# A change to a kernel

A Trainium2 kernel in raw Bass. Each change is traced through the code before it is run; then its result is given, and at the end why.

## The inputs

From the reference program:

~~~python
D_MODEL = 1024
BATCH = 1
SEQ = 256
DEPTH = 1
POOL_WINDOWS = (2, 4, 8, 16)
POOL_GROUPS = len(POOL_WINDOWS)
POOL_GROUP_DIM = D_MODEL // 16
POOL_WIDTH = POOL_GROUPS * POOL_GROUP_DIM
ATTN_PATTERNS = ((128, 1), (512, 4), (2048, 16))
N_ATTN_GROUPS = len(ATTN_PATTERNS)
HEAD_DIM = 64
HEADS_PER_GROUP = 4
N_ATTN_HEADS = N_ATTN_GROUPS * HEADS_PER_GROUP
ATTN_WIDTH = N_ATTN_HEADS * HEAD_DIM
ATTN_OUT_WIDTH = HEADS_PER_GROUP * HEAD_DIM
ROPE_THETA = 10000.0
BLOCK = 128
N_BRANCHES = 2
IN_WIDTH = POOL_WIDTH + 3 * ATTN_WIDTH + N_BRANCHES * D_MODEL
D_FF = ((8 * D_MODEL // 3 + 255) // 256) * 256
N_MOD = 9
EPS = 1e-6
DEPTH_2 = 2
GRID_W = 64
CTX_LEN = 256
N_MIXERS = 2
D_FF_2 = 2816
GMLP_D_FF = 6 * D_MODEL
GMLP_HALF = GMLP_D_FF // 2
CHUNK = 128
GMLP_GROUPS = 8
HEAD_DIM_2 = 128
N_HEADS = D_MODEL // HEAD_DIM_2
N_KV_HEADS = 2
Q_DIM = N_HEADS * HEAD_DIM_2
KV_DIM = N_KV_HEADS * HEAD_DIM_2
Q_BLOCK = 128
LN_EPS = 1e-5
RMS_EPS = 1e-6
N_B = DEPTH_2 // 2
def setup_inputs(seed=0):
    out = dict(first_inputs(seed))
    for name, value in second_inputs(seed + 1).items():
        if name != "x":
            out[name + "_2"] = value
    return out
def setup_inputs(seed=0):
    import zlib
    import numpy as np
    out = dict(_drawn_inputs(seed))
    spreads = {}
    factors = {'b_ada': 3.361,
     'g_norm_ffn1': 6.599,
     'g_norm_mix': 6.662,
     'pool_scale': 3.71,
     'g_norm_ffn2': 7.457,
     'ctx_2': 4.598,
     'b_mod_2': 3.425,
     'gmlp_ln_g_2': 8.0,
     'gmlp_ln_b_2': 8.0,
     'gmlp_b_s_2': 8.0,
     'attn_q_norm_2': 8.0,
     'attn_k_norm_2': 8.0}
    for name, (base, spread) in spreads.items():
        noise = np.random.default_rng([zlib.crc32(name.encode()), seed]).standard_normal(out[name].shape)
        drawn = base * np.exp(spread * noise) if base else spread * noise
        out[name] = __import__('jax').numpy.asarray(drawn.astype(out[name].dtype))
    for name, factor in factors.items():
        out[name] = (out[name] * factor).astype(out[name].dtype)
    return out
~~~

## The kernel

This version passes the check below. Parts that the changes do not touch are left out, as marked.

~~~python
import math
from contextlib import ExitStack
from dataclasses import dataclass
import numpy as np
import concourse.bass as bass
from concourse import mybir
F32 = mybir.dt.float32
F32R = mybir.dt.float32r
I32 = mybir.dt.int32
ALU = mybir.AluOpType
ACT = mybir.ActivationFunctionType
AX = mybir.AxisListType
P = 128
D = 1024
KT = D // P
S = 256
FT = 22
FS = 4
CT = 24
ALPHA = 4.0 ** 0.25
NEG = -1.0e30
SLABS = [[0, 1]] + [list(range(i, i + FS)) for i in range(2, FT, FS)]
ALONE = 3
PAIRS = [[i, i + 1] for i in range(0, SLABS[ALONE][0], 2)]
CSLABS = [list(range(i, i + FS)) for i in range(0, CT, FS)]
LAT, CTX, BOTH = (0, S), (S, 2 * S), (0, 2 * S)
INV2PI = float(np.float32(1.0 / (2.0 * math.pi)))
MAGIC = 12582912.0
PI_PARTS = (6.28125, float(np.float32(2.0 * math.pi - 6.28125)),
            2.0 * math.pi - 6.28125 - float(np.float32(2.0 * math.pi - 6.28125)))
LIM = 3.1415925
VECS = {}
# ... lines 33 to 38 left out
NV = _n
RING = 4
LEAD = 3
BEHIND = 2
FOLDED = 6
EARLY = 6
def halves(r):
    return range(r[0] // S, r[1] // S)
def half_of(h):
    return (h * S, h * S + S)
def slots_of(slabs, base=0, width=FS):
    return {f: base + (n % 2) * width + i for n, slab in enumerate(slabs) for i, f in enumerate(slab)}
SECTIONS = ([(0, n, 0) for n in (1, 0, 2, 4, 3)] + [(1, n, 1) for n in (1, 0, 2)]
            + [(0, n, 0) for n in (5, 6, 7, 8)] + [(1, n, 0) for n in (1, 0, 2)]
            + [(1, n, 2) for n in range(3, 9)] + [(2, n, 2) for n in range(5)] + [(2, n, 0) for n in range(5, 9)])
EARLIER = 21
def section(group, sec, whose):
    if group == 0:
        return ("ma", sec, [(0, 0)], "ba")
    both = [(1, 2 * group - 1), (2, 2 * group)]
    return (f"mm{group - 1}", sec, both[whose:whose + 1] if whose < 2 else both, f"bm{group - 1}")
PIECES = [section(*o) for o in SECTIONS]
def piece_of(which, sec):
    group, half = (which + 1) // 2, (which + 1) % 2 if which else 0
    return min(i for i, o in enumerate(SECTIONS) if o == (group, sec, half) or o == (group, sec, 2))
def mod_key(which, sec):
    p = piece_of(which, sec)
    return (16 * p + 15, [w for _, w in PIECES[p][2]].index(which))
def mod_slot(m):
    return m % 16 if m < 32 else 16 + m % 4
U_FROM = {"w1": ("n1", None), "wpqk": ("nm", None), "wv": ("nm", None), "wg": ("nm", None), "w2": ("n2", None),
# ... lines 70 to 94 left out
class Plan:
# ... lines 96 to 117 left out
    def put(self, what, **fields):
        w = Work(what, len(self.order), **fields)
        self.order.append(w)
        return w
    def bank(self, hold=False):
        while self.turn % 8 in self.held:
            self.turn += 1
        b = self.turn % 8
        self.turn += 1
        self.uses[b] += 1
        if hold:
            self.held.add(b)
        return (b, self.uses[b])
    def two_banks(self):
        while self.turn % 2 or self.turn % 8 in self.held or (self.turn + 1) % 8 in self.held:
            self.turn += 1
        return (self.bank(), self.bank())
    def fetch(self):
        if self.fetched < self.total:
            self.put("fetch", n=self.fetched)
            self.fetched += 1
    def split_next(self):
        n = self.split
        self.split += 1
        while self.fetched <= n:
            self.fetch()
        self.put("split", n=n)
        self.fetch()
    def chunk(self, name, i, lead=LEAD):
        n = len(self.stream)
        self.stream.append((name, i))
        while self.split <= min(n + lead, self.total - 1):
            self.split_next()
        self.background()
        for f in self.late.pop(n, []):
            f()
        return n
    def later(self, k, f):
        self.late.setdefault(len(self.stream) - 1 + k, []).append(f)
    def flush(self):
        while self.late:
            for f in self.late.pop(min(self.late)):
                f()
    def mod_fetch(self, done):
        m = self.mod_loads
        fresh = m < 16 or 32 <= m < 36
        if m >= self.mod_limit or not (fresh or (m - 16 if m < 32 else m - 4) < done):
            return False
        self.put("modload", n=m)
        self.mod_loads += 1
        return True
    def mod_step(self):
        m = self.mods
        if m >= self.mod_limit:
            return
        self.mods += 1
        while self.mod_loads <= m:
            assert self.mod_fetch(m)
        self.put("mod", n=m)
        while self.mod_fetch(m + 1) and self.mod_loads < m + 18:
            pass
    def mod_until(self, which, sec):
        while self.mods < 16 * (piece_of(which, sec) + 1):
            self.mod_step()
    def background(self):
        self.credit += self.rate
        for _ in range(0 if self.norming else 2):
            p = self.mods // 16
            cost = (1.0, 1.6)[len(PIECES[p][2]) - 1] if p < len(PIECES) else 1.0
            if self.credit < cost:
                return
            self.credit -= cost
            self.mod_step()
    def column(self, key, kind, which=0, sec=0):
        if kind != "scaled":
            self.mod_until(which, sec)
        at = len(self.coefs)
        self.coefs[key] = at
        self.put("coef", st=kind, at=at, q=which, f=sec, after=key)
        return key
    def fill(self, n=1):
        for _ in range(n):
            while self.filler and next(self.filler[0], "done") == "done":
                self.filler.pop(0)
    def drain(self, g):
        for _ in g:
            pass
    def tally(self, r, centred, before):
        self.nth_tally += 1
        t = dict(n=self.nth_tally, r=r, centred=centred, bank=self.bank(True), todo=[], first=True, before=before,
                 folds=[])
        self.tallies[r] = t
        return t
    def square(self, t, k, folded=FOLDED):
        j = self.squares
        self.squares += 1
        self.put("square", n=t["n"], k=k, r=t["r"], j=j, after=t["before"](k))
        if k < folded:
            t["folds"].append((k, j))
        else:
            t["todo"].append((k, j))
        if t["folds"] and (k >= folded or len(t["folds"]) > (1 if t["folds"][0][0] else 2)):
            self.fold(t, k >= folded)
        if len(t["todo"]) > BEHIND:
            self.sums(t)
    def fold(self, t, last):
        n = 2 if t["folds"][0][0] == 0 else 1
        (k, j), t["folds"] = t["folds"][n - 1], t["folds"][n:]
        for i in range(j - n + 1, j + 1):
            self.freed[i] = ("folded", (t["n"], k, "q"))
        self.put("fold", n=t["n"], k=k, r=t["r"], j=j, centred=t["centred"], after=t["before"](k))
        if last:
            assert not t["folds"]
            t["todo"].insert(0, (k, None))
    def sums(self, t):
        k, j = t["todo"].pop(0)
        if j is not None:
            self.freed[j] = ("matmul", ("sums", t["n"], k))
        self.put("sums", n=t["n"], k=k, r=t["r"], j=-1 if j is None else j, bank=t["bank"], centred=t["centred"],
                 first=t["first"], final=k == KT - 1)
        t["first"] = False
    def tallied(self, r, eps, fills):
        self.norming = True
        t = self.tallies.pop(r)
        self.fill(min(fills[0], 1))
        while t["todo"]:
            self.sums(t)
        self.put("stat", n=t["n"], r=r, bank=t["bank"], centred=t["centred"], eps=eps)
        self.fill(min(fills[0] - 1, 1))
        self.put("root", n=t["n"], r=r, bank=t["bank"], centred=t["centred"])
        b = t["bank"][0]
        self.held.discard(b)
        if self.turn % 8 == b:
            self.turn += 1
        self.fill(fills[0] - 2)
        return t
    def norm_tiles(self, what, site, t, r, fills, after, **fields):
        for k in range(KT + 1):
            self.put(what, st=site, k=k, n=t["n"], r=r, after=after, **fields)
            if k < KT:
                self.fill(fills[1])
        self.norming = False
    def rms(self, site, which, sec, gain, fills, after, ahead=0):
        if not ahead:
            t = self.tallied(LAT, 1e-6, fills)
        self.column((site, "c"), gain, which, sec + 1)
        for _ in range(ahead):
            self.split_next()
        if ahead:
            t = self.tallied(LAT, 1e-6, fills)
        self.mod_until(which, sec)
        self.norm_tiles("rms", site, t, LAT, fills, after, q=which, f=sec)
    def layer_norm(self, site, l, i, ll, sec, r, keep, fills, after):
        t = self.tallied(r, 1e-5, fills)
        li = 3 * l + i
# ... lines 273 to 278 left out
        self.norm_tiles("ln", site, t, r, fills, after, q=w, f=sec, slab=li)
# ... lines 280 to 287 left out
    def project(self, name, i, st, what, r, **fields):
        n = self.chunk(name, i)
        w = self.put(what, st=st, n=n, r=r, bank=self.bank(), **fields)
        self.used[n] = (w.id, 0)
        return w
    def ffn_in(self, st, f, q, r):
        j = self.pairs
        self.pairs += 1
        self.project(st + "i", f, st, "gate", r, f=f, j=j)
        yield
        self.project(st + "i", FT + f, st, "up", r, f=f, j=j)
        self.hidden(st, f, q, j, r)
    def hidden(self, st, f, q, j, r):
        after = tuple(self.h_free[q, h] for h in halves(r) if (q, h) in self.h_free)
        def high():
            self.put("hhi", st=st, f=f, q=q, j=j, r=r, after=after)
            def low():
                self.put("hlo", st=st, f=f, q=q, j=j, r=r)
                self.lows |= {(st, f, h) for h in halves(r)}
            self.later(1, low)
        self.later(1, high)
    def hidden_by_now(self, st, slab, r):
        while any((st, f, h) not in self.lows for f in slab for h in halves(r)):
            for f in self.late.pop(min(self.late)):
                f()
    def out_tile(self, st, n, slab, at, qs, mm, r, c, norm, final):
        per = 8 // len(slab)
        w = self.put("out", st=st, n=c, slab=at, fs=tuple(slab), qs=tuple(qs), k=mm, at=(mm % per) * len(slab), r=r,
                     bank=self.bank())
        if norm is not None and final:
            for h in halves(r):
                q = half_of(h)
                if q not in self.tallies:
                    self.tally(q, norm, lambda k, st=st, at=at, h=h: ("acc", (st, at, k, h)))
                self.square(self.tallies[q], mm)
        return w
    def outer(self, st, w_out, first, slab, at, qs, r, norm=None):
# ... lines 325 to 354 left out
    def ffn(self, st, w_out, r, gates, norm, slabs=SLABS, base=0, width=FS, early=0, alone=0, at=0):
        firsts = [sum(len(x) for x in slabs[:n]) for n in range(len(slabs))]
        slots = slots_of(slabs, base, width)
        made = []
        def out(n, norm=None):
            if not made:
                made.append(1)
                for g in gates:
                    self.column(*g)
            return self.outer(st, w_out, firsts[n], slabs[n], n + at, [slots[f] for f in slabs[n]],
                              LAT if n < alone else r, norm)
        for n, slab in enumerate(slabs):
            for f in slab:
                if f >= early:
                    yield from self.ffn_in(st, f, slots[f], LAT if n < alone else r)
                    yield
            if n:
                yield from out(n - 1)
            if 0 < n == alone - 1:
                self.rate = 4.0
        n = len(slabs) - 1
        if r is BOTH:
            self.outer_halves(st, w_out, firsts[n], slabs[n], n + at, [slots[f] for f in slabs[n]], norm)
        else:
            yield from out(n, norm)
    def wide(self, name, st, blk, per, tts, what):
        banks = tuple(self.bank(True) for _ in tts)
        for part in range(KT // per):
            c = self.chunk(name, blk * (KT // per) + part)
            w = self.put(what, st=st, n=c, k=part, f=blk, fs=tuple(tts), banks=banks, final=part == KT // per - 1)
            self.used[c] = (w.id, tts[-1])
            if w.final:
                for b in banks:
                    self.held.discard(b[0])
                if what == "gelu_v":
                    self.later(1, lambda: [self.put("v_stats", f=blk, k=tt) for tt in tts])
            yield
    def through(self, st, name, norm):
        for mm in range(KT):
            w = self.project(name, mm, st, "merge", LAT, k=mm)
            if LAT not in self.tallies:
                self.tally(LAT, norm, lambda k: ("acc", (st, 0, k, 0)))
            self.square(self.tallies[LAT], mm)
        for q in range(2 * FS):
            self.h_free[q, 0] = (w.id, 0)
        return w
def schedule(total):
# ... lines 402 to 430 left out
    def context():
        p.column(("nc", "c"), "one", 2, 1)
        p.mod_until(2, 0)
        for k in range(KT):
            p.put("ctxu", st="nc", k=k, r=CTX)
            p.later(4 + k // 2, lambda k=k: p.put("ctxscale", k=k))
            if k % 2:
                yield
        yield from p.ffn("f0", "f0p", CTX, [(("f0", 1), "half", 2, 2)], None, PAIRS, 4, 2)
# ... lines 440 to 447 left out
    def rope_one():
        i = pending.pop(0)
        p.put("rope1", k=i, bank=p.bank())
# ... lines 451 to 505 left out
    p.norm_tiles("fin", "nf", t, LAT, (2, 1), w2_last)
# ... lines 507 to 515 left out
    def last_in(st):
        return max(w.id for w in p.order if w.st == st and w.what in ("up", "gu")), 0
    p.put("closed")
    def gv(blk, tts):
        yield from p.wide("gv", "gv", blk, 2, tts, "gelu_v")
    def gv_ctx():
        for blk in range(2):
            yield from gv(blk, (2, 3))
# ... lines 524 to 535 left out
    def mix():
        c, q, j = mixes.pop(0)
        p.put("mix", f=c, j=j, bank=p.bank())
        p.hidden("go", c, q, j, BOTH)
# ... lines 540 to 569 left out
        def early(r):
            for f in range(EARLY):
                yield from p.ffn_in(st, f, slots_of(SLABS)[f], r)
                yield
# ... lines 574 to 586 left out
    def heads(t_, slot, r):
        p.project("aqk", t_, "aqk", "qk2", r, k=t_, f=slot)
        p.later(2, lambda: p.put("squares2", f=slot, r=r, bank=p.bank()))
    def kv_ctx():
        for t_ in range(2):
            heads(8 + t_, 8 + 2 * t_ + 1, CTX)
            yield
        yield from p.wide("av", "av", 0, 4, (2, 3), "v2")
# ... lines 595 to 602 left out
    def norm_head(slot, i, rope):
        steps = [lambda: p.put("spread", f=slot, k=i),
                 lambda: p.put("headnorm", f=slot, k=i, bank=p.bank())]
        return steps + ([lambda: p.put("rope2", f=slot, k=i, bank=p.bank())] if rope else [])
    def by_chunk(steps):
        steps[0]()
        for i, f in enumerate(steps[1:]):
            p.later(1 + i, f)
# ... lines 611 to 639 left out
        if 2 <= i <= n2 + 1:
            p.put("turn2", k=i - 2, bank=p.bank())
    p.column(("ao", 0), "whole", 3, 5)
    p.through("ao", "ao", True)
    qk_last = max(w.id for w in p.order if w.what == "qk2"), 0
    p.layer_norm("l11", 1, 1, 1, 6, LAT, True, (0, 0), qk_last)
    p.drain(p.ffn("f3", "f3o", LAT, [(("f3", 0), "half", 3, 8)], True))
    p.flush()
    t = p.tallied(LAT, 1e-5, (0, 0))
    for k in range(KT):
        p.put("finish", k=k, n=t["n"], r=LAT)
    assert p.mods == 16 * len(PIECES) and not p.filler
    return p
class Signal:
    def __init__(self, sem, known):
        self.sem, self.known, self.at, self.n = sem, known, {}, 0
    def of(self, key):
        return self.known[key] if self.known else 1
    def tell(self, key):
        self.n += 1
        assert key not in self.at, key
        self.at[key] = self.n
        return self.sem
class Queue:
    def __init__(self, e):
        self.e, self.passed = e, {}
    def wait_ge(self, signal, key):
        self.wait_sem(signal.sem, signal.of(key))
    def wait_sem(self, sem, value):
        if self.passed.get(id(sem), 0) < value:
            self.passed[id(sem)] = value
            self.e.wait_ge(sem, value)
SIGNALS = (
    "matmul",
    "whi", "squared", "mean2", "std", "uhi", "ufull", "rescaled", "gated", "hhi", "cond_on", "table", "pool_x", "qk_x", "v_x",
    "y_hi", "prob1", "turned1", "sigm", "gelu_u", "gelu_vx", "rowsums", "v_root", "v_normed_a", "qk2_x", "qk2_sq", "v2_x",
    "root2", "prob2", "turned2", "o_hi", "last_x",
    "ones_set", "wlo", "modded", "coef", "folded", "var", "rstd", "mrs", "normed", "ulo", "product", "hlo", "acc", "angle", "padded",
    "pooled", "roped1", "mapped", "y_lo", "masked", "weight1", "merged", "m_lo", "v_part", "v_stat", "v_normed", "mixed",
    "sq_sum", "root_inv", "spreads", "head_x", "roped2", "weight2", "o_lo", "final_x")
def build(nc, T, out, plan, known):
    ctx = ExitStack()
    with ctx:
        def sb(name, shape, dt=F32):
            return ctx.enter_context(nc.sbuf_tensor(name, shape, dt))
        def sem(name):
            return ctx.enter_context(nc.semaphore(name))
        raw = sb("raw", [P, RING, 1024])
        whi = sb("whi", [P, RING, 1024], F32R)
        wlo = sb("wlo", [P, RING, 1024], F32R)
        X = sb("X", [P, KT, 512])
# ... lines 691 to 694 left out
        SA = sb("SA", [P, 2, 512])
        GT = sb("GT", [P, 2, 512])
        SQ = sb("SQ", [P, 4, S])
        RS = sb("RS", [P, 2, 2, S])
        NT = sb("NT", [P, 2, 2, S])
        SCR = sb("SCR", [P, 12288])
        GW = sb("GW", [P, 3072])
        V = sb("V", [P, NV])
        M = sb("M", [P, 5 * 72])
        CF = sb("CF", [P, 60 * 8])
        MODS = sb("MODS", [P, 1024])
        ones = sb("ones", [P, P])
        ident = sb("ident", [P, P])
        small = sb("small", [P, 224])
        T2 = sb("T2", [P, P])
        PS = ctx.enter_context(nc.psum_tensor("PS", [P, 8, 512], F32))
# ... lines 711 to 718 left out
        def vec(name, j=0):
            a, _ = VECS[name]
            return V[:, a + j:a + j + 1]
        def vecs(name):
            base = name.rstrip("0123456789") if name[:2] in ("lg", "lb") else name
            a = VECS[base][0] + (8 * int(name[2:]) if base != name else 0)
            return V[:, a:a + 8]
        def cf(key):
            i = plan.coefs[key]
            return CF[:, 8 * i:8 * i + 8]
        def mod(which, sec):
            return M[:, which * 72 + sec * 8:which * 72 + sec * 8 + 8]
        def mod_use(m):
            return m // 16 + 1 if m < 32 else (m - 32) // 4 + 1
        ROWS = [SCR[:, 8192 + 1024 * i:9216 + 1024 * i] for i in range(3)]
        COND = [ROWS[0], ROWS[1], ROWS[2], ROWS[0], ROWS[1]]
        MB = [SCR[:, 512 * i:512 * i + 512] for i in range(16)] + [MODS[:, 0:512], MODS[:, 512:1024],
# ... lines 736 to 739 left out
        CM = SCR[:, 4608:6400]
# ... lines 741 to 744 left out
        PRS = [SCR[:, 6400:7168], GW[:, 0:768], GW[:, 768:1536]]
        PTS = [GW[:, 1536:2304].rearrange("p (t n) -> p t n", n=P), GW[:, 2304:3072].rearrange("p (t n) -> p t n", n=P)]
# ... lines 747 to 750 left out
        PAD = 16
        PD = GW[:, 0:2720].rearrange("p (w t n) -> p w t n", w=5, t=2)
        YP = [(Hh[:, t, S:2 * S], Hl[:, t, S:2 * S]) for t in range(4)]
        SG = [SCR[:, 512 * i:512 * (i + 1)] for i in range(4)]
        VN = SCR[:, :].rearrange("p (t n) -> p t n", t=4)
# ... lines 756 to 765 left out
        def flat_banks(banks):
            b = banks[0][0]
            return PS[:, b:b + 2, :].rearrange("p b n -> p (b n)")
        def head_of(slot):
            if slot < 8:
                return q2[:, slot, :]
            t, h = (slot - 8) // 2, (slot - 8) % 2
            return k2[:, t, h * S:(h + 1) * S]
        def inv_of(slot, n=1):
            return small[:, 40 + 2 * slot:40 + 2 * (slot + n)]
        def find(what, **fields):
            (w,) = [w for w in plan.order if w.what == what and all(
                {"k": w.k, "f": w.f, "st": w.st}[a] == b for a, b in fields.items())]
            return w
        def last_tally(before):
            return max(x.n for x in plan.order[:before] if x.what == "sums" and x.final)
# ... lines 782 to 834 left out
            def claim(bank):
                if bank[1] > 1:
                    name, key = emptied.get((bank[0], bank[1] - 1), ("whi", 0))
                    on.wait_ge(s[name], key)
            def three(o, lh, ll, rh, rl, start, stop):
                e.matmul(o, ll, rh, start=start, stop=False)
                e.matmul(o, lh, rl, start=False, stop=False)
                return e.matmul(o, lh, rh, start=False, stop=stop)
            def weights(n, j):
                c = slice(j * P, (j + 1) * P)
                return whi[:, n % RING, c], wlo[:, n % RING, c]
            def u_ready(st, k, r):
                for h in halves(r):
                    on.wait_ge(s["ulo"], (U_FROM[st][h], k))
# ... lines 849 to 1029 left out
        def scalar(e):
            on = Queue(e)
            def done_with(bank, name, key):
                emptied[bank] = (name, key)
            for w in plan.order:
                lo, hi = w.r
                b = w.bank[0]
                if w.what == "split":
                    on.wait_sem(s_raw[w.n % RING], 16 * (w.n // RING + 1))
                    if w.n >= RING:
                        on.wait_ge(s["matmul"], plan.used[w.n - RING])
                    e.activation(whi[:, w.n % RING, :], raw[:, w.n % RING, :], ACT.Copy).then_inc(s["whi"].tell(w.n), 1)
                elif w.what == "cond":
                    on.wait_sem(s_cond[w.n], 16)
                    e.activation(COND[w.n], COND[w.n], ACT.Silu).then_inc(s["cond_on"].tell(w.n), 1)
                elif w.what == "square":
                    if w.after is None:
                        on.wait_sem(s_x, 16)
                    else:
                        on.wait_ge(s[w.after[0]], w.after[1])
                    if w.j >= 4:
                        name, key = plan.freed[w.j - 4]
                        on.wait_ge(s[name], key)
                    if w.after and w.after[1][0] == "ao":
                        on.wait_ge(s["matmul"], ("sq2", 7))
                    e.activation(SQ[:, w.j % 4, :], X[:, w.k, lo:hi], ACT.Square).then_inc(s["squared"].tell(w.j), 1)
                elif w.what == "stat":
                    h = lo // S
                    last = ("sums", w.n, KT - 1)
                    if w.centred:
                        on.wait_ge(s["matmul"], last)
                        e.activation(RS[:, h, 0, :], PS[:, b, 0:S], ACT.Square, scale=1.0 / D).then_inc(
                            s["mean2"].tell(w.n), 1)
                    on.wait_ge(s["var"], w.n)
                    e.activation(RS[:, h, 0, :], RS[:, h, 0, :], ACT.Sqrt).then_inc(s["std"].tell(w.n), 1)
                elif w.what == "rms" and w.k < KT:
                    on.wait_ge(s["normed"], (w.st, w.k))
                    on.wait_ge(s["modded"], mod_key(w.q, w.f))
                    if w.after:
                        on.wait_ge(s["matmul"], w.after)
                    e.activation(Uh[:, w.k, lo:hi], NT[:, 0, w.k % 2, :], ACT.Identity,
                                 bias=mod(w.q, w.f)[:, w.k:w.k + 1]).then_inc(s["uhi"].tell((w.st, w.k)), 1)
                elif w.what in ("ln", "fin", "ctxu") and w.k < KT:
                    src = X[:, w.k, lo:hi]
                    if w.what == "ctxu":
                        on.wait_sem(s_ctx, 16)
                        g, bias = cf(("nc", "c")), mod(2, 0)
                        on.wait_ge(s["coef"], ("nc", "c"))
                        on.wait_ge(s["modded"], mod_key(2, 0))
                    elif w.what == "fin":
                        g, bias = cf(("nf", "c")), mod(1, 0)
                        on.wait_ge(s["coef"], ("nf", "c"))
                        on.wait_ge(s["modded"], mod_key(1, 0))
                        on.wait_ge(s["normed"], (w.st, w.k - w.k % 2))
                    else:
                        g, bias = cf((w.st, "c")), cf((w.st, "s"))
                        on.wait_ge(s["coef"], (w.st, "s"))
                        on.wait_ge(s["normed"], (w.st, w.k - w.k % 2))
                    g, bias = g[:, w.k:w.k + 1], bias[:, w.k:w.k + 1]
                    if w.after:
                        on.wait_ge(s["matmul"], w.after)
                    e.activation(Uh[:, w.k, lo:hi], src, ACT.Identity, scale=g, bias=bias).then_inc(
                        s["uhi"].tell((w.st, w.k)), 1)
                    if w.k >= 2:
# ... lines 1094 to 1201 left out
                elif w.what == "gu":
                    on.wait_ge(s["matmul"], (w.id, 0))
                    on.wait_ge(s["product"], w.j - 2)
                    e.activation(SA[:, w.j % 2, :], PS[:, b, :], ACT.Gelu).then_inc(s["gelu_u"].tell(w.f), 1)
                    done_with(w.bank, "gelu_u", w.f)
                elif w.what == "qk2":
                    on.wait_ge(s["matmul"], (w.id, 0))
                    on.wait_ge(s["matmul"], last_mix)
                    e.activation(head_of(w.f), PS[:, b, lo:hi], ACT.Copy).then_inc(s["qk2_x"].tell(w.f), 1)
                    on.wait_ge(s["matmul"], ("sums", last_tally(w.id), KT - 1))
                    for x in [x for x in plan.order[:w.id] if x.what == "qk2" and x.f % 4 == w.f % 4][-1:]:
                        on.wait_ge(s["matmul"], ("sq2", x.f))
                    e.activation(SQ[:, w.f % 4, :], PS[:, b, lo:hi], ACT.Square).then_inc(s["qk2_sq"].tell(w.f), 1)
                    done_with(w.bank, "qk2_sq", w.f)
                elif w.what == "v2" and w.final:
# ... lines 1217 to 1221 left out
                elif w.what == "roots":
                    for f in range(w.f, w.f + 4):
                        on.wait_ge(s["sq_sum"], f)
                    e.activation(inv_of(w.f, 4), inv_of(w.f, 4), ACT.Sqrt).then_inc(s["root2"].tell(w.f), 1)
                elif w.what == "score2":
                    sm = small[:, 4 * (w.k % 4):4 * (w.k % 4) + 4]
# ... lines 1228 to 1237 left out
                    e.activation(PT2[:, w.k % 2, :], PS[:, b, :], ACT.Copy).then_inc(s["turned2"].tell(w.k), 1)
                    done_with(w.bank, "turned2", w.k)
                elif w.what == "gather2":
                    h, qt = w.k // 2, w.k % 2
                    on.wait_ge(s["matmul"], ("gather2", w.k))
                    on.wait_ge(s["matmul"], w.after[h])
                    e.activation(Hh[:, h, qt * P:(qt + 1) * P], PS[:, b, 0:P], ACT.Copy).then_inc(s["o_hi"].tell(w.k), 1)
                elif w.what == "finish":
                    x = X[:, w.k, 0:S]
                    on.wait_ge(s["final_x"], (w.k, 1))
                    e.activation(x, x, ACT.Identity, scale=vec("lg", 40 + w.k), bias=vec("lb", 40 + w.k)).then_inc(
                        s["last_x"].tell(w.k), 1)
        def vector(e):
            on = Queue(e)
            def done_with(bank, name, key):
                emptied[bank] = (name, key)
            X_FROM = {"w1": (None, None), "wo": ("w1", None), "w2": ("wo", None), "f0": ("nf", "nc"), "go": ("l00", "c00"),
                      "f1": ("l01", "c01"), "f2": ("l02", "c02"), "ao": ("l10", None), "f3": ("l11", None)}
            def x_before(st, at, k, h):
                if at and (st, at - 1, k, h) in s["acc"].at:
                    on.wait_ge(s["acc"], (st, at - 1, k, h))
                    return
                was = X_FROM[st][h]
                if was is None:
                    on.wait_sem(s_x, 16)
                elif was in ("w1", "wo"):
                    on.wait_ge(s["acc"], (was, 5 if was == "w1" else 0, k, h))
                else:
                    on.wait_ge(s["rescaled"], (was, k))
            def accumulate(st, at, k, r, bank, m):
                for h in halves(r):
                    l, u = half_of(h)
                    on.wait_ge(s["matmul"], m)
                    on.wait_ge(s["coef"], (st, h))
                    x_before(st, at, k, h)
                    e.scalar_tensor_tensor(out=X[:, k, l:u], in0=PS[:, bank[0], l:u], scalar=cf((st, h))[:, k:k + 1],
                                           in1=X[:, k, l:u], op0=ALU.mult, op1=ALU.add).then_inc(
                        s["acc"].tell((st, at, k, h)), 1)
                    done_with(bank, "acc", (st, at, k, h))
            def after_angle(key):
                if key:
                    on.wait_ge(s["angle"], key - 1)
            for w in plan.order:
                lo, hi = w.r
                b = w.bank[0]
                if w.what == "start":
                    e.memset(ones[:, :], 1.0).then_inc(s["ones_set"].tell(0), 1)
                    on.wait_sem(s_vecs, 16)
                elif w.what == "split":
                    on.wait_ge(s["whi"], w.n)
                    e.tensor_tensor(wlo[:, w.n % RING, :], raw[:, w.n % RING, :], whi[:, w.n % RING, :].bitcast(F32),
                                    ALU.subtract).then_inc(s["wlo"].tell(w.n), 1)
                elif w.what == "mod":
                    name, sec, whose, bias = PIECES[w.n // 16]
                    half, j = w.n % 16 // 8, w.n % 8
                    slot = mod_slot(w.n)
                    for a, (who, which) in enumerate(whose):
# ... lines 1295 to 1303 left out
                        e.tensor_tensor_reduce(
                            out=MB[slot] if final else PS[:, 7, :], in0=MB[slot], in1=COND[row][:, 512 * half:512 * half + 512],
                            scale=1.0, scalar=o if half else vec(bias, sec * 8 + j), op0=ALU.mult, op1=ALU.add,
                            accum_out=o).then_inc(s["modded"].tell((w.n, a)), 1)
                elif w.what == "coef":
                    key, kind, o = w.after, w.st, cf(w.after)
                    if kind == "scaled":
                        e.tensor_scalar(o, vecs(w.q), ALPHA, None, ALU.mult).then_inc(s["coef"].tell(key), 1)
                    elif kind in ("half", "whole", "one", "shift"):
                        on.wait_ge(s["modded"], mod_key(w.q, w.f))
                        if kind == "shift":
                            site = key[0]
                            on.wait_ge(s["coef"], (site, "b"))
                            e.tensor_tensor(o, cf((site, "b")), mod(w.q, w.f), ALU.add).then_inc(s["coef"].tell(key), 1)
                        elif kind == "one":
                            e.tensor_scalar(o, mod(w.q, w.f), 1.0, None, ALU.add).then_inc(s["coef"].tell(key), 1)
                        else:
                            e.tensor_scalar(o, mod(w.q, w.f), 0.5 if kind == "half" else 1.0, None,
                                            ALU.mult).then_inc(s["coef"].tell(key), 1)
                    else:
                        on.wait_ge(s["modded"], mod_key(w.q, w.f))
                        e.scalar_tensor_tensor(out=o, in0=mod(w.q, w.f), scalar=1.0, in1=vecs(kind), op0=ALU.add,
                                               op1=ALU.mult).then_inc(s["coef"].tell(key), 1)
                elif w.what == "fold":
                    ax, aq = NT[:, lo // S, 0, :], NT[:, lo // S, 1, :]
                    x0 = X[:, 0, lo:hi] if w.k == 1 else ax
                    q0 = SQ[:, (w.j - 1) % 4, :] if w.k == 1 else aq
                    if w.k > 1:
                        on.wait_ge(s["folded"], (w.n, w.k - 1, "q"))
                    on.wait_ge(s[w.after[0]], w.after[1])
                    if w.centred:
                        e.tensor_tensor(ax, x0, X[:, w.k, lo:hi], ALU.add).then_inc(s["folded"].tell((w.n, w.k, "x")), 1)
                    on.wait_ge(s["squared"], w.j)
                    e.tensor_tensor(aq, q0, SQ[:, w.j % 4, :], ALU.add).then_inc(s["folded"].tell((w.n, w.k, "q")), 1)
                elif w.what == "stat":
                    h = lo // S
                    rs, sq = RS[:, h, 0, :], PS[:, b, S:2 * S]
                    if w.centred:
                        on.wait_ge(s["mean2"], w.n)
                        e.scalar_tensor_tensor(out=rs, in0=sq, scalar=1.0 / D, in1=rs, op0=ALU.mult,
                                               op1=ALU.subtract).then_inc(s["rstd"].tell((w.n, "raw")), 1)
                        on.wait_ge(s["rstd"], (w.n, "raw"))
                        e.tensor_scalar(rs, rs, 0.0, w.eps, ALU.max, ALU.add).then_inc(s["var"].tell(w.n), 1)
                    else:
                        on.wait_ge(s["matmul"], ("sums", w.n, KT - 1))
                        e.tensor_scalar(rs, sq, 1.0 / D, w.eps, ALU.mult, ALU.add).then_inc(s["var"].tell(w.n), 1)
                        done_with(w.bank, "var", w.n)
                elif w.what == "root":
                    h = lo // S
                    rs, mr = RS[:, h, 0, :], RS[:, h, 1, :]
                    on.wait_ge(s["std"], w.n)
                    e.reciprocal(rs, rs).then_inc(s["rstd"].tell(w.n), 1)
                    if w.centred:
                        on.wait_ge(s["rstd"], w.n)
                        e.scalar_tensor_tensor(out=mr, in0=PS[:, b, 0:S], scalar=1.0 / D, in1=rs, op0=ALU.mult,
                                               op1=ALU.mult).then_inc(s["mrs"].tell(w.n), 1)
                        done_with(w.bank, "mrs", w.n)
                elif w.what == "rms":
                    if w.k < KT:
                        on.wait_ge(s["rstd"], w.n)
                        on.wait_ge(s["coef"], (w.st, "c"))
                        if w.k >= 2:
                            on.wait_ge(s["ulo"], (w.st, w.k - 2))
                        e.scalar_tensor_tensor(out=NT[:, 0, w.k % 2, :], in0=X[:, w.k, lo:hi], scalar=cf((w.st, "c"))[:, w.k:w.k + 1],
                                               in1=RS[:, 0, 0, :], op0=ALU.mult, op1=ALU.mult).then_inc(
                            s["normed"].tell((w.st, w.k)), 1)
                    if w.k:
                        k = w.k - 1
                        on.wait_ge(s["uhi"], (w.st, k))
                        e.scalar_tensor_tensor(out=Ul[:, k, lo:hi], in0=NT[:, 0, k % 2, :], scalar=mod(w.q, w.f)[:, k:k + 1],
                                               in1=Uh[:, k, lo:hi].bitcast(F32), op0=ALU.add, op1=ALU.subtract).then_inc(
                            s["ulo"].tell((w.st, k)), 1)
                elif w.what in ("ln", "fin", "ctxu"):
                    h = lo // S
                    if w.what != "ctxu" and w.k < KT and w.k % 2 == 0:
                        x = X[:, w.k:w.k + 2, lo:hi]
                        rs, mr = (RS[:, h, i, :].unsqueeze(1).broadcast_to([P, 2, S]) for i in range(2))
                        if w.what == "fin":
                            on.wait_ge(s["rstd"], w.n)
                            e.tensor_tensor(x, x, rs, ALU.mult).then_inc(s["normed"].tell((w.st, w.k)), 1)
                        else:
                            on.wait_ge(s["mrs"], w.n)
                            e.tensor_tensor(x, x, rs, ALU.mult).then_inc(s["normed"].tell((w.st, w.k, "x")), 1)
                            on.wait_ge(s["normed"], (w.st, w.k, "x"))
                            e.tensor_tensor(x, x, mr, ALU.subtract).then_inc(s["normed"].tell((w.st, w.k)), 1)
                    low = w.k if w.what == "ctxu" else w.k - 1
                    if low >= 0 and w.k <= KT:
                        on.wait_ge(s["ufull"], (w.st, low))
                        e.tensor_tensor(Ul[:, low, lo:hi], NT[:, h, low % 2, :], Uh[:, low, lo:hi].bitcast(F32),
                                        ALU.subtract).then_inc(s["ulo"].tell((w.st, low)), 1)
                elif w.what == "up":
                    on.wait_ge(s["matmul"], (w.id, 0))
                    on.wait_ge(s["gated"], w.j)
                    if w.j >= 2:
                        on.wait_ge(s["hlo"], ("j", w.j - 2))
                    e.tensor_tensor(GT[:, w.j % 2, lo:hi], SA[:, w.j % 2, lo:hi], PS[:, b, lo:hi], ALU.mult).then_inc(
                        s["product"].tell(w.j), 1)
                    done_with(w.bank, "product", w.j)
                elif w.what == "hlo":
                    on.wait_ge(s["hhi"], w.j)
                    e.tensor_tensor(Hl[:, w.q, lo:hi], GT[:, w.j % 2, lo:hi], Hh[:, w.q, lo:hi].bitcast(F32),
                                    ALU.subtract).then_inc(s["hlo"].tell(("j", w.j)), 1)
                    for h in halves(w.r):
                        s["hlo"].at[w.st, w.f, h] = s["hlo"].n
# ... lines 1408 to 1566 left out
                    e.tensor_tensor(o, o, u, ALU.mult).then_inc(s["product"].tell(w.j), 1)
# ... lines 1568 to 1575 left out
                elif w.what == "spread":
# ... lines 1577 to 1582 left out
                    e.tensor_tensor(NT[:, 0, w.f % 2, :].rearrange("p (t n) -> p t n", t=2),
                                    ident[:, :].unsqueeze(1).broadcast_to([P, 2, P]),
                                    inv_of(w.f).unsqueeze(2).broadcast_to([P, 2, P]), ALU.mult).then_inc(
                        s["spreads"].tell(w.f), 1)
                elif w.what == "headnorm":
# ... lines 1588 to 1593 left out
                elif w.what == "rope2":
# ... lines 1595 to 1599 left out
                    on.wait_ge(s["roped2"], (w.f, "cos"))
                    e.tensor_tensor(dst, dst, g, ALU.add).then_inc(s["roped2"].tell(w.f), 1)
                elif w.what == "score2":
                    sm = small[:, 4 * (w.k % 4):4 * (w.k % 4) + 4]
# ... lines 1604 to 1615 left out
                elif w.what == "gather2":
                    h, qt = w.k // 2, w.k % 2
                    c = slice(qt * P, (qt + 1) * P)
                    on.wait_ge(s["o_hi"], w.k)
                    e.tensor_tensor(Hl[:, h, c], PS[:, b, 0:P], Hh[:, h, c].bitcast(F32), ALU.subtract).then_inc(
                        s["o_lo"].tell(w.k), 1)
                    done_with(w.bank, "o_lo", w.k)
                elif w.what == "finish":
                    x = X[:, w.k, 0:S]
                    on.wait_ge(s["mrs"], w.n)
                    e.tensor_tensor(x, x, RS[:, 0, 0, :], ALU.mult).then_inc(s["final_x"].tell((w.k, 0)), 1)
                    on.wait_ge(s["final_x"], (w.k, 0))
                    e.tensor_tensor(x, x, RS[:, 0, 1, :], ALU.subtract).then_inc(s["final_x"].tell((w.k, 1)), 1)
        with nc.Block() as block:
            block.tensor(tensor)
            block.scalar(scalar)
            block.vector(vector)
            block.sync(sync)
        return {name: x.at for name, x in s.items()} | {"emptied": emptied}
def tiles_k(w, order=None):
    m = w.shape[1] // P
    t = w.reshape(KT, P, m, P).transpose(2, 1, 0, 3).reshape(m, P, D)
    return np.ascontiguousarray(t if order is None else t[order])
def tiles_slab(w, slabs):
    out = []
    for s in slabs:
        n = len(s)
        t = w[s[0] * P:(s[-1] + 1) * P].reshape(n, P, KT, P).transpose(2, 0, 1, 3)
        out.append(t.reshape(n, 8, P, P).transpose(0, 2, 1, 3).reshape(n, P, D))
    return np.ascontiguousarray(np.concatenate(out))
def tiles_wide(w, n):
    nb, kk = w.shape[1] // n, D // n
    t = w.reshape(KT // kk, kk, P, nb, n).transpose(3, 0, 2, 1, 4)
    return np.ascontiguousarray(t.reshape(nb * (KT // kk), P, D))
def by_feature(v):
    return np.asarray(v).reshape(-1, P).T
def kernel(**inputs):
# ... lines 1653 to 1656 left out
    I = {k: _np.asarray(v) for k, v in inputs.items()}
# ... lines 1658 to 1663 left out
    parts = {
# ... lines 1665 to 1668 left out
        "fr": _np.tile(inv, 4),
# ... lines 1670 to 1728 left out
    c2[:, 0:256] = _np.tile(_np.cos(ang).T, (2, 1))
    c2[:, 256:512] = _np.tile(_np.sin(ang).T, (2, 1))
# ... lines 1731 to 1736 left out
    for _ in range(2):
        nc = _bacc.Bacc("TRN2", target_bir_lowering=False, num_devices=1, dynamic_dma_scratch_size=4096)
        T = {}
        for name in a:
            v = arrays[f"in_{name}"]
            T[name] = nc.dram_tensor(f"in_{name}", v.shape, _mybir.dt.from_np(v.dtype), kind="ExternalInput").ap()
        out = nc.dram_tensor("out_0", (D, S), F32, kind="ExternalOutput").ap()
# ... lines 1744 to 1747 left out
~~~

## The check

Each version is built for the chip and then run in the instruction-level simulator with its race detector on. The run must end, and the outputs must be finite and agree with the reference within bounds. A version can fail by a data race, a semaphore race, a deadlock, NaN or inf, wrong values, a read of memory that it has not written, or a refusal by the build. The simulator fills memory that was never written with NaN and refuses most reads of bytes that still belong to an earlier tile. The race detector takes semaphore waits and drains, with what follows from them, as order. Queue order serves between TensorE's matmuls and transposes, except in the row-tile case below; on another engine it does not order a compute instruction's write after an earlier compute instruction's read, whatever the distance. It also counts as data races, when nothing orders them, two engines on one PSUM bank and 32-partition quadrant, reads included; two matmuls from different row tiles of one tiling mode into one bank and quadrant; and two Pool instructions in which different Q7 cores both read or both write the same 16 partitions, the cores being counted from each operand's start partition. A wait on an engine's compute instruction covers its earlier compute instructions. Most reads of SBUF or PSUM bytes last written under another tensor's name are refused, padding included.

## Change 1, to the kernel above

~~~diff
--- before.py
+++ after.py
@@ -207,6 +207,7 @@
         t = dict(n=self.nth_tally, r=r, centred=centred, bank=self.bank(True), todo=[], first=True, before=before,
                  folds=[])
         self.tallies[r] = t
+        self.put("sqrt_table")
         return t
     def square(self, t, k, folded=FOLDED):
         j = self.squares
@@ -243,17 +244,28 @@
         while t["todo"]:
             self.sums(t)
         self.put("stat", n=t["n"], r=r, bank=t["bank"], centred=t["centred"], eps=eps)
+        if t["centred"]:
+            self.centre(t, 0)
         self.fill(min(fills[0] - 1, 1))
-        self.put("root", n=t["n"], r=r, bank=t["bank"], centred=t["centred"])
+        self.put("root", n=t["n"], r=r)
+        if not t["centred"]:
+            self.release(t)
+        self.fill(fills[0] - 2)
+        return t
+    def centre(self, t, k):
+        self.put("centre", n=t["n"], k=k, r=t["r"], bank=t["bank"])
+        if k == KT - 2:
+            self.release(t)
+    def release(self, t):
         b = t["bank"][0]
         self.held.discard(b)
         if self.turn % 8 == b:
             self.turn += 1
-        self.fill(fills[0] - 2)
-        return t
     def norm_tiles(self, what, site, t, r, fills, after, **fields):
         for k in range(KT + 1):
             self.put(what, st=site, k=k, n=t["n"], r=r, after=after, **fields)
+            if t["centred"] and k in (0, 2, 4):
+                self.centre(t, k + 2)
             if k < KT:
                 self.fill(fills[1])
         self.norming = False
@@ -646,6 +658,8 @@
     p.drain(p.ffn("f3", "f3o", LAT, [(("f3", 0), "half", 3, 8)], True))
     p.flush()
     t = p.tallied(LAT, 1e-5, (0, 0))
+    for k in (2, 4, 6):
+        p.centre(t, k)
     for k in range(KT):
         p.put("finish", k=k, n=t["n"], r=LAT)
     assert p.mods == 16 * len(PIECES) and not p.filler
@@ -674,7 +688,7 @@
     "whi", "squared", "mean2", "std", "uhi", "ufull", "rescaled", "gated", "hhi", "cond_on", "table", "pool_x", "qk_x", "v_x",
     "y_hi", "prob1", "turned1", "sigm", "gelu_u", "gelu_vx", "rowsums", "v_root", "v_normed_a", "qk2_x", "qk2_sq", "v2_x",
     "root2", "prob2", "turned2", "o_hi", "last_x",
-    "ones_set", "wlo", "modded", "coef", "folded", "var", "rstd", "mrs", "normed", "ulo", "product", "hlo", "acc", "angle", "padded",
+    "ones_set", "wlo", "modded", "coef", "folded", "var", "rstd", "centred", "normed", "ulo", "product", "hlo", "acc", "angle", "padded",
     "pooled", "roped1", "mapped", "y_lo", "masked", "weight1", "merged", "m_lo", "v_part", "v_stat", "v_normed", "mixed",
     "sq_sum", "root_inv", "spreads", "head_x", "roped2", "weight2", "o_lo", "final_x")
 def build(nc, T, out, plan, known):
@@ -1042,6 +1056,9 @@
                 elif w.what == "cond":
                     on.wait_sem(s_cond[w.n], 16)
                     e.activation(COND[w.n], COND[w.n], ACT.Silu).then_inc(s["cond_on"].tell(w.n), 1)
+                elif w.what == "sqrt_table":
+                    on.wait_ge(s["ones_set"], 0)
+                    e.activation(small[:, 216:217], ones[:, 0:1], ACT.Sqrt)
                 elif w.what == "square":
                     if w.after is None:
                         on.wait_sem(s_x, 16)
@@ -1244,7 +1261,7 @@
                     e.activation(Hh[:, h, qt * P:(qt + 1) * P], PS[:, b, 0:P], ACT.Copy).then_inc(s["o_hi"].tell(w.k), 1)
                 elif w.what == "finish":
                     x = X[:, w.k, 0:S]
-                    on.wait_ge(s["final_x"], (w.k, 1))
+                    on.wait_ge(s["final_x"], w.k)
                     e.activation(x, x, ACT.Identity, scale=vec("lg", 40 + w.k), bias=vec("lb", 40 + w.k)).then_inc(
                         s["last_x"].tell(w.k), 1)
         def vector(e):
@@ -1349,15 +1366,15 @@
                         e.tensor_scalar(rs, sq, 1.0 / D, w.eps, ALU.mult, ALU.add).then_inc(s["var"].tell(w.n), 1)
                         done_with(w.bank, "var", w.n)
                 elif w.what == "root":
-                    h = lo // S
-                    rs, mr = RS[:, h, 0, :], RS[:, h, 1, :]
+                    rs = RS[:, lo // S, 0, :]
                     on.wait_ge(s["std"], w.n)
                     e.reciprocal(rs, rs).then_inc(s["rstd"].tell(w.n), 1)
-                    if w.centred:
-                        on.wait_ge(s["rstd"], w.n)
-                        e.scalar_tensor_tensor(out=mr, in0=PS[:, b, 0:S], scalar=1.0 / D, in1=rs, op0=ALU.mult,
-                                               op1=ALU.mult).then_inc(s["mrs"].tell(w.n), 1)
-                        done_with(w.bank, "mrs", w.n)
+                elif w.what == "centre":
+                    x = X[:, w.k:w.k + 2, lo:hi]
+                    on.wait_ge(s["mean2"], w.n)
+                    e.scalar_tensor_tensor(out=x, in0=PS[:, b, 0:S].unsqueeze(1).broadcast_to([P, 2, S]), scalar=-1.0 / D,
+                                           in1=x, op0=ALU.mult, op1=ALU.add).then_inc(s["centred"].tell((w.n, w.k)), 1)
+                    done_with(w.bank, "centred", (w.n, w.k))
                 elif w.what == "rms":
                     if w.k < KT:
                         on.wait_ge(s["rstd"], w.n)
@@ -1377,15 +1394,11 @@
                     h = lo // S
                     if w.what != "ctxu" and w.k < KT and w.k % 2 == 0:
                         x = X[:, w.k:w.k + 2, lo:hi]
-                        rs, mr = (RS[:, h, i, :].unsqueeze(1).broadcast_to([P, 2, S]) for i in range(2))
-                        if w.what == "fin":
-                            on.wait_ge(s["rstd"], w.n)
-                            e.tensor_tensor(x, x, rs, ALU.mult).then_inc(s["normed"].tell((w.st, w.k)), 1)
-                        else:
-                            on.wait_ge(s["mrs"], w.n)
-                            e.tensor_tensor(x, x, rs, ALU.mult).then_inc(s["normed"].tell((w.st, w.k, "x")), 1)
-                            on.wait_ge(s["normed"], (w.st, w.k, "x"))
-                            e.tensor_tensor(x, x, mr, ALU.subtract).then_inc(s["normed"].tell((w.st, w.k)), 1)
+                        rs = RS[:, h, 0, :].unsqueeze(1).broadcast_to([P, 2, S])
+                        if w.what == "ln":
+                            on.wait_ge(s["centred"], (w.n, w.k))
+                        on.wait_ge(s["rstd"], w.n)
+                        e.tensor_tensor(x, x, rs, ALU.mult).then_inc(s["normed"].tell((w.st, w.k)), 1)
                     low = w.k if w.what == "ctxu" else w.k - 1
                     if low >= 0 and w.k <= KT:
                         on.wait_ge(s["ufull"], (w.st, low))
@@ -1622,10 +1635,9 @@
                     done_with(w.bank, "o_lo", w.k)
                 elif w.what == "finish":
                     x = X[:, w.k, 0:S]
-                    on.wait_ge(s["mrs"], w.n)
-                    e.tensor_tensor(x, x, RS[:, 0, 0, :], ALU.mult).then_inc(s["final_x"].tell((w.k, 0)), 1)
-                    on.wait_ge(s["final_x"], (w.k, 0))
-                    e.tensor_tensor(x, x, RS[:, 0, 1, :], ALU.subtract).then_inc(s["final_x"].tell((w.k, 1)), 1)
+                    on.wait_ge(s["centred"], (w.n, w.k - w.k % 2))
+                    on.wait_ge(s["rstd"], w.n)
+                    e.tensor_tensor(x, x, RS[:, 0, 0, :], ALU.mult).then_inc(s["final_x"].tell(w.k), 1)
         with nc.Block() as block:
             block.tensor(tensor)
             block.scalar(scalar)
~~~

### Trace

1. The diff by hunk.
- `tally` puts a new `sqrt_table` item after reserving a bank.
- `tallied` puts `centre(t, 0)` after `stat` when centred. `root` loses its bank and flag. The uncentred bank is released after `root`, and the centred one in `centre` at k = KT-2 = 6.
- `norm_tiles` puts centre 2, 4, 6 after tiles 0, 2, 4.
- The tail puts centre 2, 4, 6 before `finish`.
- SIGNALS swaps `mrs` for `centred` in the same place.
- Scalar gets a [P,1] Sqrt from `ones` into `small[:,216:217]`. `finish` now waits `final_x` with key `w.k`.
- Vector `root` keeps only the reciprocal. `centre` subtracts the mean from two tiles of X. `ln` and `finish` keep one multiply, by `RS[:, h, 0, :]`.

2. Arithmetic. `PS[:, b, 0:S]` is the sum over features, since the removed code scaled it by 1/D to get the mean. Before: x·r − (sum/D)·r. After: (x + sum·(−1/D))·r. These are equal. The variance uses the PSUM sums and RS, not X, and `stat` precedes `centre`, so it is unaffected. `fin` had no subtraction before and has none now.

3. Operands of `centre`. in0 is [P,2,S], made by broadcasting a [P,S] PSUM slice. in1 and out are both the same X view [P,2,S]. Only one tensor input is in PSUM, which the Trainium skill's PSUM page requires of a VectorE instruction. Output is fp32 in SBUF, at exactly the input's addresses. Tiles 6 and 7 are the last pair, inside KT = 8.

4. Can `centre` overwrite X while something still reads it? Squares on Scalar read X[k], folds on Vector read X[k], and unfolded `sums` on Tensor may read X[6], X[7]. Centre waits `mean2` of n. Scalar issues mean2 only after `on.wait_ge(s["matmul"], last)`, where last is ("sums", n, 7). The todo list is emptied before `stat`. Each `fold` signals `folded`, and each sum consumes its square. The last fold, at k = 6, is inserted ahead of the remaining sums at index 0. The exact waits in `sums` are left out, but those operands come from `squared` and `folded`. So the chain squares/folds → matmul → mean2 → centre covers all three kinds of reader.

5. RAW trips for ln. k=0: vector order is stat, centre 0, root, ln 0. ln 0 waits `centred` (n,0) and `rstd` n, then multiplies. Centre 2 comes next, on tiles 2 and 3, which are disjoint. ln 1 does only the low part. ln 2 waits (n,2), already told. Centre 4 follows ln 2 and centre 6 follows ln 4, whose key ln 6 waits. ln 8 has k = KT and skips the multiply. Every key precedes its wait in one order list, so there is no cycle.

6. Finish. The keys waited are 0,0,2,2,4,4,6,6. Key 0 is told in `tallied`, and 2, 4, 6 in the three added items. Tile 7: wait (n,6), `rstd`, multiply, tell `final_x` 7. Scalar waits `final_x` 7, then scales X[7]. The old tuple keys are gone on both sides.

7. Does removing the `mrs` waits open a hazard on RS? The RS[:,h,1] half is no longer used by printed code. RS[:,h,0] is next written by a later mean2 on Scalar. The last ln reader tells `normed` 6, and Scalar itself waits it for tile 6. `finish` has no later tally. Whether an omitted line names `mrs` cannot be seen; the three printed users are all changed.

8. Bank b. Readers: mean2 on Scalar, then stat on Vector after waiting `mean2`, then the four centres on Vector. Thus no two engines read together. `held` keeps b until centre 6 is put, and `done_with` last records ("centred",(n,6)). The next `claim` waits on that key, so the matmul follows the last read. For uncentred sites `done_with(w.bank, "var", w.n)` still stands, and release comes after `root` as before. Root no longer needs its bank, because its PSUM read is gone.

9. Could longer holding starve `bank()` or `two_banks()`? Fillers now run while one more bank is held. Two tallies plus a two-bank `wide` still leave single banks. Whether an aligned pair is always free depends partly on lines left out, so this stays a small residual.

10. `sqrt_table` as an instruction. `ones` is set on Vector by `start`, which has no wait before its memset, and Scalar waits `ones_set`, so the read is ordered and initialised. It has no increment, and no printed line reads column 216. The printed `small` uses are 0:16 and 40 up to 40+2·12 = 64, so column 216 of 224 is in bounds. Omitted uses are unseen. Default fields suffice for `w.r` and `w.bank`, as they do for `closed`.

11. Do repeated sqrt_table writes race? In `outer_halves` the order is tally of the CTX half, its squares, then tally of the LAT half, its squares. The first square waits `acc` of its half, which does not depend on the first dummy. The two Scalar writes to column 216 carry no increment of their own. Nothing reads that column, so no write-after-read arises, which is the case the check names for queue order. The skill's PSUM page states that ScalarE's queue is strict FIFO. The passing `tensor_tensor_reduce` also sends non-final products to the one discard area `PS[:, 7, :]`, with printed waits not separating neighbours, though lines 1295 to 1303 are left out. Without the left-out lines, that does not show whether same-engine discard writes are accepted.

12. Tables. The skill's ScalarE page says a missing function yields garbage, but the compiler back end places a load before each activation that needs one. The dummy Sqrt therefore cannot corrupt a following Square or Gelu.

13. Weighing. The riskiest data access is `centre` writing X in place; `on.wait_ge(s["mean2"], w.n)` closes it behind the last sums. The remaining doubt is the unsignalled dummy write at column 216: a possible write-after-write report, or a hidden user of that column. Bank pairing is a lesser doubt. The forecast is a pass.

Verdict before the run: it passes the check (chance of passing: 77 in 100).

### Result

The version passed the check. It also gave the right result on a Trainium2 chip.

## Why change 1 passed

A near version failed with a data race:

~~~text
PsumBankConflict: PSUM bank conflict (core 0): Activation READ(PS) and the earlier DVE READ(PS) both use PSUM bank 6, partitions 0-31, and nothing orders them: the earlier instruction is DVE instruction #1761 and engine Activation is only synchronized with DVE instructions through #1760.
[cut]
~~~

From that version to this one:

~~~diff
--- before.py
+++ after.py
@@ -244,9 +244,7 @@
         while t["todo"]:
             self.sums(t)
+        self.put("stat", n=t["n"], r=r, bank=t["bank"], centred=t["centred"], eps=eps)
         if t["centred"]:
             self.centre(t, 0)
-        self.put("stat", n=t["n"], r=r, bank=t["bank"], centred=t["centred"], eps=eps)
-        if t["centred"]:
-            self.centre(t, 2)
         self.fill(min(fills[0] - 1, 1))
         self.put("root", n=t["n"], r=r)
@@ -267,6 +265,6 @@
         for k in range(KT + 1):
             self.put(what, st=site, k=k, n=t["n"], r=r, after=after, **fields)
-            if t["centred"] and k in (0, 2):
-                self.centre(t, k + 4)
+            if t["centred"] and k in (0, 2, 4):
+                self.centre(t, k + 2)
             if k < KT:
                 self.fill(fills[1])
@@ -661,5 +659,5 @@
     p.flush()
     t = p.tallied(LAT, 1e-5, (0, 0))
-    for k in (4, 6):
+    for k in (2, 4, 6):
         p.centre(t, k)
     for k in range(KT):
@@ -1374,5 +1372,5 @@
                 elif w.what == "centre":
                     x = X[:, w.k:w.k + 2, lo:hi]
-                    on.wait_ge(s["matmul"], ("sums", w.n, KT - 1))
+                    on.wait_ge(s["mean2"], w.n)
                     e.scalar_tensor_tensor(out=x, in0=PS[:, b, 0:S].unsqueeze(1).broadcast_to([P, 2, S]), scalar=-1.0 / D,
                                            in1=x, op0=ALU.mult, op1=ALU.add).then_inc(s["centred"].tell((w.n, w.k)), 1)
~~~

The easiest break was PSUM itself. The sums bank has readers on two engines, as it had before the change: Scalar's `mean2` activation reads `PS[:, b, 0:S]`, and every `centre` on Vector reads the same slice. Both become ready at the same last sums matmul. `on.wait_ge(s["mean2"], w.n)`, which Vector meets first in `stat`, holds Vector until Scalar's read has completed. Vector's `stat` is now put before `centre(t, 0)`, and its own read also comes after that wait.

The near version put `centre(t, 0)` before `stat` and let it wait only for `("sums", w.n, KT - 1)`. Scalar's read waited for that matmul too, so neither read was ordered after the other. The message names an Activation read and the earlier DVE read #1761 in bank 6, with Activation synchronized only through #1760. In the printed code the pair that fits is `mean2` and `centre(t, 0)`.

The deciding rule, in the check and on the Trainium skill's PSUM page, is that two engines on one bank and quadrant collide, reads included.

The X update holds as well: `mean2` waits for the last sums matmul. After `centre`, the bank passes on through `done_with(w.bank, "centred", (w.n, w.k))`, and for a centred tally `release` is called only at `k == KT - 2`.

The trace in hindsight. The forecast was right, and step 8 decided it: `mean2` on Scalar, then `stat`, then the centres. Step 13 ranked the X write first, though its line also closes the bank conflict.

Step 4, "The last fold, at k = 6": the item is put while square 6 is handled, but it carries k = 5, the last below `FOLDED`.

Step 7, "the three printed users": four printed lines outside `SIGNALS` used `mrs`, namely the tell, the `done_with` and two waits. All four are changed.

The pass settles step 9's bank pairing and step 10's hidden users, for this checker. Steps 4, 7, 9 and 10 rested partly on left-out lines, and step 11 on an inference.

To carry over. When arithmetic that reads a PSUM bank is moved on one engine, find every other engine's read of that bank and the wait that orders the two; a shared wait on the producing matmul does not separate them.
